# A change to a kernel

A Trainium2 kernel in raw Bass. Each change is traced through the code before it is run; then its result is given, and at the end why.

## The inputs

From the reference program:

~~~python
D_MODEL = 1024
BATCH = 1
SEQ = 512
DEPTH = 1
DEC_BATCH = 1
DEC_SEQ = 64
PAST_LEN = 128
CHUNK = 64
GLA_HEADS = 4
GLA_DK = D_MODEL // (2 * GLA_HEADS)
GLA_DV = D_MODEL // GLA_HEADS
GLA_RANK = 16
GLA_GATE_TAU = 16.0
DSA_HEADS = 8
DSA_KV_HEADS = 2
DSA_HEAD_DIM = 64
IDX_HEADS = 4
IDX_DIM = 64
IDX_SCALE = (IDX_HEADS * IDX_DIM) ** -0.5
TOPK_MAX = 256
QUERY_BLOCK = 128
FFN_DIM = 2816
CONV_W = 3
EPS = 1e-6
IN_SIZES = (GLA_HEADS * GLA_DK, GLA_HEADS * GLA_DK, GLA_HEADS * GLA_DV, GLA_RANK, GLA_HEADS * GLA_DV,
            DSA_HEADS * DSA_HEAD_DIM, DSA_KV_HEADS * DSA_HEAD_DIM, DSA_KV_HEADS * DSA_HEAD_DIM,
            IDX_HEADS * IDX_DIM, IDX_DIM, IDX_HEADS, 2 * D_MODEL)
D_IN = sum(IN_SIZES)
kernel_name = 'gla_dsa_convffn_stream_step'
_drawn_inputs = setup_inputs
def setup_inputs(seed: int = 0) -> dict:
    key = jax.random.key(seed)
    ks = jax.random.split(key, 24)
    nrm = jax.random.normal
    f32 = jnp.float32
    G, hd = DSA_KV_HEADS, DSA_HEAD_DIM
    def gain(k, n):
        return 1.0 + 0.02 * nrm(k, (DEPTH, n), f32)
    return {
        'x_prompt': nrm(ks[0], (BATCH, SEQ, D_MODEL), f32),
        'x_sample': nrm(ks[1], (DEC_BATCH, DEC_SEQ, D_MODEL), f32),
        'cache_k': nrm(ks[2], (DEPTH, DEC_BATCH, PAST_LEN, G, hd), f32),
        'cache_v': nrm(ks[3], (DEPTH, DEC_BATCH, PAST_LEN, G, hd), f32),
        'cache_k_idx': nrm(ks[4], (DEPTH, DEC_BATCH, PAST_LEN, IDX_DIM), f32),
        'state_gla': nrm(ks[5], (DEPTH, DEC_BATCH, GLA_HEADS, GLA_DK, GLA_DV), f32),
        'state_ffn_conv': nrm(ks[6], (DEPTH, DEC_BATCH, CONV_W - 1, 2 * FFN_DIM), f32),
        'attn_pre_norm': gain(ks[7], D_MODEL),
        'w_in': nrm(ks[8], (DEPTH, D_MODEL, D_IN), f32) * D_MODEL ** -0.5,
        'w_gla_gate_up': nrm(ks[9], (DEPTH, GLA_RANK, GLA_HEADS * GLA_DK), f32) * GLA_RANK ** -0.5,
        'b_gla_gate': 0.1 * nrm(ks[10], (DEPTH, GLA_HEADS * GLA_DK), f32),
        'gla_head_norm': gain(ks[11], GLA_DV),
        'w_branch_gla': nrm(ks[12], (DEPTH, GLA_HEADS * GLA_DV, D_MODEL), f32) * (GLA_HEADS * GLA_DV) ** -0.5,
        'w_branch_dsa': nrm(ks[13], (DEPTH, DSA_HEADS * hd, D_MODEL), f32) * (DSA_HEADS * hd) ** -0.5,
        'w_out': nrm(ks[14], (DEPTH, D_MODEL, D_MODEL), f32) * D_MODEL ** -0.5,
        'attn_post_norm': gain(ks[15], D_MODEL),
        'ffn_pre_norm': gain(ks[16], D_MODEL),
        'w_up': nrm(ks[17], (DEPTH, D_MODEL, 2 * FFN_DIM), f32) * D_MODEL ** -0.5,
        'conv_w': nrm(ks[18], (DEPTH, CONV_W, 2 * FFN_DIM), f32) * CONV_W ** -0.5,
        'conv_b': 0.02 * nrm(ks[19], (DEPTH, 2 * FFN_DIM), f32),
        'w_down': nrm(ks[20], (DEPTH, FFN_DIM, D_MODEL), f32) * FFN_DIM ** -0.5,
        'ffn_post_norm': gain(ks[21], D_MODEL),
    }
def setup_inputs(seed=0):
    import zlib
    import numpy as np
    out = dict(_drawn_inputs(seed))
    spreads = {}
    factors = {'gla_head_norm': 3.579,
     'attn_post_norm': 3.464,
     'ffn_pre_norm': 2.861,
     'conv_b': 3.493,
     'ffn_post_norm': 4.74}
    for name, (base, spread) in spreads.items():
        noise = np.random.default_rng([zlib.crc32(name.encode()), seed]).standard_normal(out[name].shape)
        drawn = base * np.exp(spread * noise) if base else spread * noise
        out[name] = __import__('jax').numpy.asarray(drawn.astype(out[name].dtype))
    for name, factor in factors.items():
        out[name] = (out[name] * factor).astype(out[name].dtype)
    return out
~~~

## The kernel

This version passes the check below. Parts that the changes do not touch are left out, as marked.

~~~python
from contextlib import ExitStack
import concourse.bass as bass
from concourse import mybir
F32 = mybir.dt.float32
F32R = mybir.dt.float32r
U32 = mybir.dt.uint32
ACT = mybir.ActivationFunctionType
ALU = mybir.AluOpType
P = 128
D = 1024
KD = D // P
SEQ = 512
DEC = 64
PAST = 128
T = DEC + SEQ
HALF = T // 2
# ... lines 17 to 20 left out
QH, KVH, HD = 8, 2, 64
# ... lines 22 to 25 left out
FFN = 2816
# ... lines 27 to 37 left out
CU = 2 + DEC + 2 + SEQ
# ... lines 39 to 51 left out
PANELS = [("kv", 0), ("kv", 1), ("iq", 0), ("aq", 0), ("aq", 1)]
PANELS += [(k, i) for k, n in (("gq", 2), ("gk", 2), ("gv", 4), ("gr", 4), ("ga", 4), ("gb", 4)) for i in range(n)]
BRANCH0 = len(PANELS)
# ... lines 55 to 68 left out
        self.first, self.last = first, last
# ... lines 70 to 84 left out
    return sum(j.last and 0 in j.tiles for j in JOBS[:JOBS.index(job) + 1])
# ... lines 86 to 89 left out
def plan_slots():
    slots, unit = [], 0
    def blocks(kind, which):
        nonlocal unit
        first = PANELS.index((kind, 0))
# ... lines 95 to 104 left out
    for p in range(4):
        for tt in range(TILES):
            ends = tt % 2 == 1 or tt == TILES - 1
            slots.append(Slot("gv", p, tt, PANELS.index(("gv", p)), tt == 0, tt == TILES - 1, unit, ends))
# ... lines 109 to 113 left out
    blocks("ga", range(8))
    blocks("gb", range(8))
# ... lines 116 to 118 left out
ATT_TILES = [1, 0, 2, 3, 4]
NATT = len(ATT_TILES) * QH
# ... lines 121 to 123 left out
ATT_SLOTS = [n for n, s in enumerate(SLOTS) if n >= AT_ATT and s.kind != "z"][:NATT + 4]
AT_GLA = ATT_SLOTS[-1] + 1
AT_NORM = AT_GLA + len(GLA_STEPS) + 2
# ... lines 127 to 141 stand in the diff
        aux.setdefault(s, []).append(op)
    put(2, ("keyt", 0))
# ... lines 144 to 150 left out
    for n, s in enumerate(ATT_SLOTS):
# ... lines 152 to 156 left out
    for h in range(GH):
        put(AT_NORM + 4 * h, ("square", h))
        put(AT_NORM + 4 * h + 2, ("norm", h))
        put(AT_NORM + 4 * h + 3, ("scale", h))
        put(AT_NORM + 4 * h + 5, ("gsplit", h))
    rounds = [(i, r) for i, tt in enumerate(IDX_TILES) for r in range((TOPK_S if tt == 0 else TOPK_P) // 8)]
    s = AT_IDX + 1
    n, room = 0, 0
    while n < len(rounds):
# ... lines 166 to 170 left out
            n += 1
        s += 1
# ... lines 173 to 179 stand in the diff
            put(n, ("soft", s_.i))
            put(n + 1, ("scan", s_.i))
# ... lines 182 to 194 left out
TAILS_BANK = 3
def seven(j):
# ... lines 197 to 204 stand in the diff
    return (i, 0) if r == 1 else (i - 1, 1)
POOL_SPLITS = [s.panel + 1 for s in SLOTS[8:AT_GLA - 12] if s.opens]
Z_UNIT = [s.unit for s in SLOTS if s.kind == "z"]
def layer_kernel(nc, A, O):
# ... lines 209 to 211 left out
    sums_dram = nc.dram_tensor("sums_scratch", (len(SAVED), P, 2048), F32, kind="Internal").ap()
    with ExitStack() as ctx:
        base = (nc.sbuf_base + 63) // 64 * 64
        def at(name, shape, dtype, offset):
            size = 4
            for d in shape[1:]:
                size *= d
            assert base + offset + size <= nc.sbuf_usable_end, name
            return nc.alloc_sbuf_tensor_at(name, shape, dtype, offset=base + offset)
        def sem(name):
            return ctx.enter_context(nc.semaphore(name))
        ps = ctx.enter_context(nc.psum_tensor("ps", [P, 8, 512], F32))
# ... lines 224 to 247 left out
        o1 = o + 38912
# ... lines 249 to 261 left out
        o2 = o1 + 29856
        aqt = at("aqt", [P, 4, T], F32, o2)
        state = at("state", [P, 2, GH, DV], F32, o2 + 9216)
        k_lo = at("k_lo", [P, KVH, PAST + T], F32R, o2 + 9216)
        tmp = at("tmp", [P, 3, T], F32, o2 + 17408)
        wgu_in = at("wgu_in", [P, GH * DK], F32, o2 + 17408)
        stage = at("stage", [P, 2, T], F32, o2 + 24320)
        gpre = at("gpre", [P, D], F32, o2 + 24320)
        junk = at("junk", [P, D], F32, o2 + 17408)
        o3 = o2 + 28928
        score = [at(f"score{i}", [P, width(tt)], F32, o3 + off)
                 for i, (tt, off) in enumerate(zip(IDX_TILES, (0, 768, 1792, 3328)))]
# ... lines 274 to 282 left out
        k_cross = at("k_cross", [P, GH, P], F32, o3 + 6144)
        q_tile = at("q_tile", [P, GH, P], F32, o3 + 8192)
# ... lines 285 to 291 stand in the diff
        ts_raw = at("ts_raw", [P, 4, 2, 4, HALF], F32, o)
        qhi = at("qhi", [P, 1536], F32R, o + 36864)
# ... lines 294 to 296 left out
        hb = at("hb", [P, 2, CU], F32, o + 53792)
        ca = at("ca", [P, CU], F32, o + 58432)
        p7 = at("p7", [P, 2, HALF], F32, o + 60768)
# ... lines 300 to 338 left out
        o_turned, o_ready = sem("o_turned"), sem("o_ready")
# ... lines 340 to 347 left out
        silu_loaded, ghi_ready, glo_ready, dhi_ready, dlo_ready = (
            sem("silu_loaded"), sem("ghi_ready"), sem("glo_ready"), sem("dhi_ready"), sem("dlo_ready"))
# ... lines 350 to 356 left out
        prod_done = {k: sem(f"product{k}_done") for k in range(1, 8)}
        y_seeded, z_seeded, p7_ready = sem("y_seeded"), sem("z_seeded"), sem("p7_ready")
# ... lines 359 to 366 stand in the diff
        taps_in, taps_done, conv_done = sem("taps_in"), sem("taps_done"), sem("conv_done")
        h_ready, rim_ready, gelu_ready, u_ready, uhi_ready, ulo_ready, tails_saved = (
# ... lines 369 to 372 left out
        out_ready, stored, y_stored = sem("out_ready"), sem("stored"), sem("y_stored")
        w_in, w_up, w_down = A["w_in"][0], A["w_up"][0], A["w_down"][0]
        def cols_of(w, c0, n, k0=0, k=KD):
            return w[k0 * P:(k0 + k) * P, c0:c0 + n].rearrange("(k p) c -> p k c", p=P)
        def up_loads(j, r):
            d = raw[:, r, :].rearrange("p (k n) -> p k n", n=P)
            a, b = (w_up[:, bass.ds(j * P + FFN * g, P)].rearrange("(k p) c -> p k c", p=P) for g in range(2))
            return [(d[:, 4:12, :], a), (d[:, 0:4, :], b[:, 0:4, :]), (d[:, 12:16, :], b[:, 4:8, :])]
        def panel_loads(p):
            kind, i = PANELS[p]
# ... lines 383 to 423 left out
        def a_quads(j, k0):
            return w_up[k0 * P:(k0 + 4) * P, bass.ds(j * P, P)].rearrange("(k p) c -> p k c", p=P)
        def b_quads(j, k0):
            return w_up[k0 * P:(k0 + 4) * P, bass.ds(j * P + FFN, P)].rearrange("(k p) c -> p k c", p=P)
        def order(i, r):
            return 2 * i + r - SEVEN0
        def wait_panel_used(eng, p):
# ... lines 431 to 435 left out
            elif p < OUT0:
                eng.wait_ge(unit_done, UNITS1 + 2 * (p - BRANCH0) + 2)
            elif UP0 <= p < DOWN0 and seven(p - UP0):
                eng.wait_ge(prod_done[3], p - UP0 - SEVEN0 + 1)
# ... lines 440 to 456 left out
        def _(sp):
# ... lines 458 to 460 left out
            def load(p):
                if p == DOWN0:
                    sp.wait_ge(a1_lo, SEVENS - 1)
                    sp.wait_ge(a2_lo, SEVENS - 1)
                    sp.wait_ge(b2_lo, SEVENS - 1)
                elif p == DOWN0 + 1:
                    sp.wait_ge(s13_lo, SEVENS)
                    sp.wait_ge(s24_lo, SEVENS)
                elif p >= 2:
# ... lines 470 to 503 stand in the diff
                if p == 1:
                    ck, cv = A["cache_k"][0, 0], A["cache_v"][0, 0]
# ... lines 506 to 517 left out
                    sp.wait_ge(b2_lo, order(i, -1))
                for d, s in up_loads(2 * i, up_slot(0)):
                    sp.dma_start(d, s).then_inc(raw_loaded[up_slot(0)], 16)
# ... lines 521 to 528 stand in the diff
                sp.dma_start(raw[:, up_slot(1), :], sums_dram[bass.ds(i - 2, 1)].rearrange("o p c -> p (o c)"))\
                    .then_inc(raw_loaded[up_slot(1)], 16)
            def quads(i):
# ... lines 532 to 534 left out
                sp.dma_start(d[:, 0:4, :], a_quads(j, 0)).then_inc(a1_loaded, 16)
                return d, j, s
            def more_quads(d, j, s):
                sp.wait_ge(prod_done[2], s)
                sp.dma_start(d[:, 4:8, :], a_quads(j, 4)).then_inc(a2_loaded, 16)
                sp.wait_ge(prod_done[4], s)
                sp.dma_start(d[:, 8:12, :], b_quads(j, 4)).then_inc(b2_loaded, 16)
# ... lines 542 to 554 left out
            sp.wait_ge(prod_done[3], SEVENS)
# ... lines 556 to 567 left out
            sp.wait_ge(stored, 16 * (8 + 2))
        @block.gpsimd
        def _(pool):
            chain = [0]
            def link(ins):
                chain[0] += 1
                ins.then_inc(pool_chain, 1)
                pool.wait_ge(pool_chain, chain[0])
# ... lines 576 to 591 left out
            link(nc.gpsimd.memset(restart[:, :], 1.0))
# ... lines 593 to 596 left out
            link(nc.gpsimd.memset(bias0[:, :], 0.0))
# ... lines 598 to 601 left out
            pool.dma_start(kp, k_idx[:, 1:TILES, 0:128]).then_inc(stored, 16)
            pool.dma_start(ip, k_idx[:, 1:TILES, 128:192]).then_inc(stored, 16)
            pool.dma_start(O["k_s"][0, 0].rearrange("s g d -> s (g d)"), k_idx[0:DEC, 0, 0:128]).then_inc(stored, 16)
            pool.dma_start(O["kidx_s"][0, 0], k_idx[0:DEC, 0, 128:192]).then_inc(stored, 16)
            pool.dma_start(vp, v_low[:, 1:TILES, 20:148]).then_inc(stored, 16)
            pool.dma_start(O["v_s"][0, 0].rearrange("s g d -> s (g d)"), v_low[0:DEC, 0, 20:148]).then_inc(stored, 16)
            def pool_split(p):
                pool.wait_ge(hi_ready, p + 1)
                if p - 1 not in POOL_SPLITS:
                    pool.wait_ge(lo_ready, p)
                for q in range(4):
# ... lines 613 to 618 stand in the diff
                    pool_split(slot.panel + 1)
                if slot.kind in ("gr", "ga", "gb") and slot.ends:
                    pool.wait_ge(unit_free[slot.unit % 2], slot.unit // 2 + 1)
                    dst = silu_dram[slot.i] if slot.kind == "gr" else gate_dram[slot.i + (8 if slot.kind == "gb" else 0)]
# ... lines 623 to 628 stand in the diff
                        nc.gpsimd.memset(state[:, 1, :, :], 0.0).then_inc(pads_zero, 1)
                    if op == "gla":
                        step, tt = GLA_STEPS[n]
                        if n == 0:
                            pool.wait_ge(o_ready, len(ATT_TILES))
# ... lines 634 to 636 left out
                        elif step == "a":
# ... lines 638 to 640 left out
                            nc.gpsimd.tensor_tensor(q_tile[:, :, CHUNK:P], gq[:, :, b:b + CHUNK],
                                                    ebl[:, :, 2 * tt - 1:2 * tt].to_broadcast([P, GH, CHUNK]), ALU.mult).then_inc(q_scaled, 1)
                        if step == "b" and tt + 1 < TILES:
# ... lines 644 to 646 left out
                            nc.gpsimd.tensor_tensor(k_left[:, :, 0:CHUNK], krem[:, :, a:b],
                                                    ebl[:, :, 2 * tt + 2:2 * tt + 3].to_broadcast([P, GH, CHUNK]), ALU.mult).then_inc(k_scaled, 1)
# ... lines 649 to 651 left out
                    if op == "square":
                        pool.wait_ge(gla_b, TILES)
                        if n == 0:
                            pool.wait_ge(state_ready, TILES)
                            pool.dma_start(O["gla_s"][0, 0].rearrange("h d v -> d h v"), state[:, 0, :, :]).then_inc(stored, 16)
                            pool.dma_start(O["gla_p"][0, 0].rearrange("h d v -> d h v"), state[:, 1, :, :]).then_inc(stored, 16)
# ... lines 658 to 677 left out
            pool.wait_ge(stored, 16 * 8)
# ... lines 679 to 706 left out
            def tails(i, r, sums):
                j = 2 * i + r
                for g, h in enumerate((ha, hb)):
# ... lines 710 to 714 left out
                    else:
                        pool.wait_ge(c22_ready, order(i, r) + 1)
# ... lines 717 to 738 left out
            pool.dma_start(O["conv_s"][0, 0].rearrange("j (b p) -> (j b) p", p=P), conv_rows[0:2 * nb, 0, :]).then_inc(stored, 16)
            pool.dma_start(O["conv_p"][0, 0].rearrange("j (b p) -> (j b) p", p=P), conv_rows[0:2 * nb, 1, :]).then_inc(stored, 16)
        @block.scalar
        def _(act):
            chain = [0]
            def link(ins):
                chain[0] += 1
                ins.then_inc(act_chain, 1)
                act.wait_ge(act_chain, chain[0])
# ... lines 748 to 766 left out
            def root(tt):
                nc.scalar.activation(rstd[:, tt:tt + 1], ssq[:, tt:tt + 1], ACT.Sqrt, scale=1.0 / D, bias=eps).then_inc(root_ready, 1)
# ... lines 769 to 791 left out
            def copy_unit(slot):
# ... lines 793 to 801 left out
                elif slot.kind == "gq":
                    nc.scalar.activation(feat(gq[:, i, :]), src, ACT.Copy, scale=DK ** -0.5).then_inc(free, 1)
# ... lines 804 to 832 left out
            def aux(op, n):
# ... lines 834 to 854 left out
                elif op == "isplit":
                    c = tok(IDX_TILES[n])
                    if n == 0:
                        act.wait_ge(unit_free[0], 1)
                        act.wait_ge(unit_free[1], 1)
                        act.wait_ge(stored, 16 * 6)
# ... lines 861 to 876 left out
                elif op == "att":
# ... lines 878 to 889 left out
                    if n < NATT:
                        w = width(ATT_TILES[n // QH])
                        act.wait_ge(masked, n + 1)
                        nc.scalar.activation(lg[:, n % 3, 0:w], lg[:, n % 3, 0:w], ACT.Exp, bias=negmax[:, n % 3:n % 3 + 1],
                                             scale=-1.0, accum_out=rowsum[:, n % 4:n % 4 + 1]).then_inc(probs_ready, 1)
# ... lines 895 to 897 left out
                    if m >= 0 and m % QH == QH - 1:
# ... lines 899 to 902 left out
                        nc.scalar.activation(aqt[:, :, tok(tt).start:tok(tt).start + k],
                                             ps[:, 4 + (n + 1) % 2, :].rearrange("p (b c) -> p b c", b=4)[:, :, 0:k], ACT.Copy).then_inc(o_ready, 1)
# ... lines 905 to 910 left out
                elif op == "decay":
                    z, a, b = tmp[:, 0, :], tmp[:, 1, :], tmp[:, 2, :]
                    act.wait_ge(diff_ready, n + 1)
                    nc.scalar.activation(b, b, ACT.Exp, scale=1.0 / TAU).then_inc(decay_exp, 1)
                    nc.scalar.activation(z, a, ACT.Exp, scale=1.0 / TAU).then_inc(decay_exp, 1)
# ... lines 916 to 918 left out
                    nc.scalar.activation(a, a, ACT.Exp, scale=-1.0 / TAU).then_inc(decay_exp, 1)
# ... lines 920 to 938 left out
                elif op == "norm":
                    act.wait_ge(norm_summed, n + 1)
                    if n >= 1:
                        act.wait_ge(head_out, n)
                    nc.scalar.activation(feat(tmp[:, 2, :]), ps[:, 4:6, 0:HALF], ACT.Sqrt, scale=1.0 / DV, bias=eps)\
# ... lines 944 to 955 stand in the diff
                    copy_unit(slot)
                for op, n in AUX.get(s, []):
# ... lines 958 to 965 left out
            def merged_hi(q):
                for m in range(2):
                    act.wait_ge(merged, 2 * q + m + 1)
                    nc.scalar.activation(xhi[:, bass.ds(2 * q + m, 1), :], tmp[:, m:m + 1, :], ACT.Copy, scale=0.5)\
                        .then_inc(mhi_ready, 1)
            split(BRANCH0 + 1)
            split(BRANCH0 + 2)
# ... lines 973 to 1021 left out
            second = slice(4 + HALF, CU)
# ... lines 1023 to 1039 left out
            def sums_hi(i, r, half):
                slot = up_slot(r)
                c = slice(1024 * half, 1024 * half + 1024)
                if r == 0:
                    act.wait_ge(bsum_ready, 4 * (i - 2) + 2 * half + 2)
# ... lines 1045 to 1053 left out
            def plain_rows(i, r, g):
# ... lines 1055 to 1061 left out
                nc.scalar.activation(h[:, r, 4 + DEC:4 + HALF], ps[:, pair, DEC:HALF], ACT.Copy)
                nc.scalar.activation(h[:, r, second], ps[:, pair + 1, 0:HALF], ACT.Copy).then_inc(h_ready, 1)
            def seed_y(i, r):
# ... lines 1065 to 1070 left out
                nc.scalar.activation(ps[:, b + 1, 0:HALF], ps[:, b, 0:HALF], ACT.Copy).then_inc(y_seeded, 1)
            def seed_z(i, r):
# ... lines 1073 to 1076 left out
                nc.scalar.activation(ps[:, b + 2, 0:HALF], ps[:, b + 1, 0:HALF], ACT.Copy).then_inc(z_seeded, 1)
            def seventh(i, r):
                b, s = 4 * (1 - r), order(i, r)
                act.wait_ge(prod_done[7], s + 1)
# ... lines 1081 to 1087 stand in the diff
                act.wait_ge(conv_done, 2 * (2 * i + r) - 3)
                act.wait_ge(tails_saved, 4 * (2 * i + r) - 6)
                nc.scalar.activation(ha[:, r, 2:2 + DEC], ps[:, b, 0:DEC], ACT.Copy)
                nc.scalar.activation(ha[:, r, 4 + DEC:4 + HALF], ps[:, b, DEC:HALF], ACT.Copy).then_inc(c11_ready, 1)
            def rows_12(i, r):
                b, s = 4 * (1 - r), order(i, r)
                act.wait_ge(prod_done[3], s + 1)
                nc.scalar.activation(ha[:, r, second], ps[:, b + 2, 0:HALF], ACT.Copy).then_inc(c12_ready, 1)
            def first_tap(i, r, g, sums):
                j, s = 2 * i + r, order(i, r)
                h, c = ((ha, ca), (hb, cb))[g]
                if not sums:
# ... lines 1100 to 1103 left out
                else:
                    act.wait_ge(c22_ready, s + 1)
# ... lines 1106 to 1108 left out
                nc.scalar.activation(c[:, 0:UW], h[:, r, 2:CU], ACT.Identity, scale=cw2[:, b], bias=cbias[:, b]).then_inc(taps_in, 1)
# ... lines 1110 to 1113 left out
            def token_hi(t):
                act.wait_ge(t_made, t + 1)
                nc.scalar.activation(ts[:, t, 0, :, :], ts_raw[:, t, 1, :, :], ACT.Copy).then_inc(t_hi, 1)
            def down_hi(g):
                k, c = DK_GROUPS[g]
                act.wait_ge(u_ready, k + c if g < 3 else KF)
                if g <= 2:
                    act.wait_ge((prod_done[6], prod_done[5], prod_done[4])[g], SEVENS)
# ... lines 1122 to 1228 left out
        def _(dve):
            chain = [0]
            def link(ins):
                chain[0] += 1
                ins.then_inc(dve_chain, 1)
                dve.wait_ge(dve_chain, chain[0])
            def split(p):
# ... lines 1236 to 1241 left out
                nc.vector.tensor_tensor(wlo[:, p % 2, 0:n], raw[:, p % 2, 0:n], whi[:, p % 2, 0:n].bitcast(F32),
                                        ALU.subtract).then_inc(lo_ready, 1)
            def feat(ap):
                return ap.rearrange("p (a b) -> p a b", a=2)
            def head(tt):
# ... lines 1247 to 1252 left out
                nc.vector.scalar_tensor_tensor(out=x_tok[0:k, tt, :], in0=x_tok[0:k, tt, :], scalar=rstd[0:k, c],
                                               in1=gpre[0:k, :], op0=ALU.mult, op1=ALU.mult).then_inc(xn_ready, 1)
            def rest(tt):
                for kh in range(2):
# ... lines 1257 to 1260 left out
                    nc.vector.tensor_tensor(xlo[:, 4 * kh:4 * kh + 4, c], ps[:, 5 + t % 3, :].rearrange("p (k c) -> p k c", k=4)[:, :, 0:k],
                                            xhi[:, 4 * kh:4 * kh + 4, c].bitcast(F32), ALU.subtract).then_inc(xlo_ready, 1)
# ... lines 1263 to 1290 left out
            def aux(op, n):
# ... lines 1292 to 1309 left out
                elif op == "isplit":
# ... lines 1311 to 1315 left out
                    nc.vector.tensor_tensor(q_split[0:64, f + 1:f + IH:2, :], iqt[64:128, :, c],
                                            q_split[64:128, f + 1:f + IH:2, :].bitcast(F32), ALU.subtract).then_inc(q_ready, 1)
# ... lines 1318 to 1343 left out
                elif op == "att":
                    if n < NATT:
# ... lines 1346 to 1353 left out
                        nc.vector.tensor_tensor_reduce(out=lg[:, n % 3, 0:w], in0=ps[:, 4 + n % 2, 0:w], in1=bias[:, 0:w],
                                                       scale=-HD ** -0.5, scalar=3.0e38, op0=ALU.add, op1=ALU.min,
                                                       accum_out=negmax[:, n % 3:n % 3 + 1]).then_inc(masked, 1)
                    m = n - 3
                    if 0 <= m < NATT:
# ... lines 1359 to 1365 left out
                        nc.vector.tensor_scalar(otok[:, HD * h:HD * h + HD], ps[:, 7, HD * g:HD * g + HD],
                                                rinv[:, m % 2:m % 2 + 1], None, ALU.mult).then_inc(o_scaled, 1)
                    if n % 4 == 3 and n + 5 < NATT:
                        query_lo(n // QH + 1, n % QH // 4)
                elif op == "scan":
# ... lines 1371 to 1375 left out
                    nc.vector.tensor_tensor(b.rearrange("p (n c) -> p n c", c=CHUNK),
                                            ac[:, :, CHUNK - 1:CHUNK].to_broadcast([P, NCH, CHUNK]), ac, ALU.subtract).then_inc(diff_ready, 1)
                elif op == "apply":
                    z, a, b = tmp[:, 0, :], tmp[:, 1, :], tmp[:, 2, :]
                    dve.wait_ge(decay_exp, 3 * n + 1)
                    nc.vector.tensor_tensor(krem[:, n, :], gk[:, n, :], b, ALU.mult).then_inc(decay_used, 1)
                    dve.wait_ge(decay_exp, 3 * n + 2)
                    nc.vector.tensor_tensor(gq[:, n, :], gq[:, n, :], z, ALU.mult).then_inc(decay_used, 1)
                    dve.wait_ge(decay_exp, 3 * n + 3)
                    nc.vector.tensor_tensor(gk[:, n, :], gk[:, n, :], a, ALU.mult).then_inc(decay_used, 1)
# ... lines 1386 to 1401 left out
                elif op == "square":
                    dve.wait_ge(sq_made, n + 1)
                    nc.vector.tensor_tensor(tmp[:, 0, :], tmp[:, 0, :], tmp[:, 1, :], ALU.add).then_inc(sq_ready, 1)
                elif op == "scale":
                    rs = tmp[:, 2, :]
                    dve.wait_ge(head_root, n + 1)
                    link(nc.vector.reciprocal(rs, rs))
                    dve.wait_ge(silu_loaded, 16 * (n + 1))
                    for d in range(2):
                        y = got[:, 2 * n + d, :]
                        link(nc.vector.tensor_tensor(y, y, rs, ALU.mult))
                        ins = nc.vector.scalar_tensor_tensor(out=y, in0=y, scalar=gnh[:, d:d + 1], in1=silu_in[:, d, :],
                                                             op0=ALU.mult, op1=ALU.mult)
                    ins.then_inc(head_out, 1)
                elif op == "gsplit":
# ... lines 1417 to 1432 stand in the diff
            for s, slot in enumerate(SLOTS):
                if slot.kind == "gr" and slot.ends:
# ... lines 1435 to 1437 left out
                    nc.vector.scalar_tensor_tensor(out=st, in0=st, scalar=1.0, in1=ps[:, pair:pair + 2, 0:HALF],
                                                   op0=ALU.add, op1=ALU.mult).then_inc(unit_free[slot.unit % 2], 1)
                for op, n in AUX.get(s, []):
# ... lines 1441 to 1443 left out
            def branch_split(q, g):
                slot, n = branch_ring(g + 1)
                dve.wait_ge(hi_ready, BRANCH0 + 2 * q + g + 2)
                nc.vector.tensor_tensor(wlo[:, slot, 0:n], raw[:, slot, 0:n], whi[:, slot, 0:n].bitcast(F32), ALU.subtract)\
                    .then_inc(lo_ready, 1)
            def merge(q, first=False):
                for g in range(2):
                    branch_split(q, g)
                    for m in range(2):
# ... lines 1453 to 1465 left out
                        if g == 1:
                            dve.wait_ge(unit_free[b], (UNITS1 + m) // 2 + 2 * q + 2)
                            f = tmp[:, m, :]
                            nc.vector.tensor_tensor(f, f, tmp[:, 2, :], ALU.add).then_inc(merged, 1)
# ... lines 1470 to 1479 left out
            def wide_copy(job, t, y, gain, low, first):
# ... lines 1481 to 1484 left out
                if tt == 0:
                    dve.wait_ge(sample_low, sample_order(job))
                    nc.vector.tensor_tensor(y[0:k, 0, c], src, low[0:k, 512:1024], ALU.add).then_inc(sample_summed, 1)
                    src = y[0:k, 0, c]
                dve.wait_ge(wide_squared, wide_order(job, t))
                nc.vector.tensor_tensor(y[0:k, tt, c], src, gain[0:k, c], ALU.mult).then_inc(wide_free, 1)
                if first:
                    h = 2 * tt + job.n
                    nc.vector.tensor_scalar(wfirst[0:k, tt:tt + 1], wsq[0:k, h:h + 1], 1.0 / D, EPS, ALU.mult, ALU.add).then_inc(first_half, 1)
# ... lines 1494 to 1498 left out
            def residual(tt, copied):
                k = rows(tt)
                row_scale(tt, 0, copied)
                nc.vector.scalar_tensor_tensor(out=x_re[0:k, tt, :], in0=y_tok[0:k, tt, :], scalar=wsum[0:k, tt:tt + 1],
                                               in1=x_re[0:k, tt, :], op0=ALU.mult, op1=ALU.add).then_inc(x1_ready, 1)
            def second_norm(tt):
# ... lines 1505 to 1509 left out
                nc.vector.scalar_tensor_tensor(out=xn_tok[0:k, tt % 2, :], in0=x_re[0:k, tt, :], scalar=rstd[0:k, tt:tt + 1],
                                               in1=gffn[0:k, :], op0=ALU.mult, op1=ALU.mult).then_inc(xn2_ready, 1)
            def second_lo(tt):
                k = rows(tt)
                for kh in range(2):
                    c = slice(tok(tt).start, tok(tt).start + k)
                    dve.wait_ge(x2hi_ready, 2 * tt + kh + 1)
                    nc.vector.tensor_tensor(xlo[:, 4 * kh:4 * kh + 4, c],
                                            ps[:, TURN_BANKS[tt][kh], :].rearrange("p (k c) -> p k c", k=4)[:, :, 0:k],
                                            xhi[:, 4 * kh:4 * kh + 4, c].bitcast(F32), ALU.subtract).then_inc(x2lo_ready, 1)
            dve.wait_ge(posts_loaded, 32)
            closed = 0
            for what, *n in OUT_PLAN:
# ... lines 1523 to 1531 left out
                elif what == "norm":
# ... lines 1533 to 1535 left out
            first, second = slice(0, HALF), slice(4 + HALF, CU)
            b11, b12, b21, b22 = (x_all[:, 4 * k:4 * k + 4, HALF * t:HALF * t + HALF] for k in range(2) for t in range(2))
            t2, t1, t3, t4 = (ts_raw[:, t, 1, :, :] for t in range(4))
            def token_lo(t):
                dve.wait_ge(t_hi, t + 1)
                nc.vector.tensor_tensor(ts[:, t, 1, :, :], ts_raw[:, t, 1, :, :], ts[:, t, 0, :, :].bitcast(F32), ALU.subtract)\
                    .then_inc(t_lo, 1)
            def plain_split(i, r):
                slot = up_slot(r)
                dve.wait_ge(hi_ready, UP0 + 2 * i + r + 1)
                nc.vector.tensor_tensor(wlo[:, slot, :], raw[:, slot, :], whi[:, slot, :].bitcast(F32), ALU.subtract).then_inc(lo_ready, 1)
            slot0 = up_slot(0)
            b1, a1, a2, b2 = (raw[:, slot0, 512 * b:512 * b + 512] for b in range(4))
            s1, s3, s2, s4 = (bsum[:, slot0, 512 * b:512 * b + 512] for b in range(4))
            def block_sums(i, half):
                if half == 0:
                    dve.wait_ge(raw_loaded[slot0], up_loaded(i, 0))
                    if isinstance(i, int) and i == 2:
                        dve.wait_ge(unit_done, UNITS2 + plain_rows_done(1, 0, 1))
# ... lines 1555 to 1566 stand in the diff
                src = raw[:, slot0, 512 * q + 512:512 * q + 1024] if r == 0 else qraw[:, c]
                nc.vector.tensor_tensor(qlo[:, c], src, qhi[:, c].bitcast(F32), ALU.subtract).then_inc((a1_lo, a2_lo, b2_lo)[q], 1)
            def sums_lo(i, r, half):
                slot = up_slot(r)
                c = slice(1024 * half, 1024 * half + 1024)
                dve.wait_ge((s13_hi, s24_hi)[half], order(i, r) + 1)
                src = bsum[:, slot, c] if r == 0 else raw[:, slot, c]
                nc.vector.tensor_tensor(wlo[:, slot, c], src, whi[:, slot, c].bitcast(F32), ALU.subtract).then_inc((s13_lo, s24_lo)[half], 1)
            def rows_22(i, r):
                b, s = 4 * (1 - r), order(i, r)
                dve.wait_ge(prod_done[5], s + 1)
# ... lines 1578 to 1589 stand in the diff
                h, c = ((ha, ca), (hb, cb))[g]
                b = bass.ds(j + KF * g, 1)
                dve.wait_ge(taps_in, 2 * j + g + 1)
                dve.wait_ge(rim_ready, 2 * j + g + 1)
                cc, hr = c[:, 0:UW], h[:, r, :]
                nc.vector.scalar_tensor_tensor(out=cc, in0=hr[:, 1:CU - 1], scalar=cw1[:, b], in1=cc, op0=ALU.mult, op1=ALU.add)\
                    .then_inc(taps_done, 1)
                dve.wait_ge(taps_done, 2 * j + g + 1)
                nc.vector.scalar_tensor_tensor(out=cc, in0=hr[:, 0:CU - 2], scalar=cw0[:, b], in1=cc, op0=ALU.mult, op1=ALU.add)\
                    .then_inc(conv_done, 1)
            def gated(i, r):
# ... lines 1601 to 1603 left out
                nc.vector.tensor_tensor(u_all[:, bass.ds(j, 1), :], ca[:, 0:UW].rearrange("p (o c) -> p o c", o=1),
                                        cb[:, :].rearrange("p (o c) -> p o c", o=1), ALU.mult).then_inc(u_ready, 1)
# ... lines 1606 to 1645 left out
            def down_lo(g):
                k, c = DK_GROUPS[g]
                dve.wait_ge(uhi_ready, g + 1)
                nc.vector.tensor_tensor(us[:, k:k + c, 0:DEC], u_all[:, k:k + c, 0:DEC], us[:, k:k + c, DEC:2 * DEC].bitcast(F32), ALU.subtract)
# ... lines 1650 to 1660 stand in the diff
            conv(0, 0, 1)
            gated(0, 0)
# ... lines 1663 to 1673 left out
            block_sums(2, 0)
            block_sums(2, 1)
# ... lines 1676 to 1686 left out
            for q, job in enumerate(DOWN_JOBS):
# ... lines 1688 to 1691 left out
                if job.last:
                    for t in range(TILES):
# ... lines 1694 to 1696 left out
                        if job.n == 1:
# ... lines 1698 to 1700 left out
                            nc.vector.scalar_tensor_tensor(out=y2_tok[0:k, t, :], in0=y2_tok[0:k, t, :], scalar=wsum[0:k, t:t + 1],
                                                           in1=x1_back[t % 4][0:k, :], op0=ALU.mult, op1=ALU.add).then_inc(out_ready, 1)
        @block.tensor
        def _(pe):
# ... lines 1705 to 2010 left out
            b11, b21, b22 = ((xhi[:, k, t], xlo[:, k, t]) for k, t in ((slice(0, 4), a), (slice(4, 8), a), (slice(4, 8), b)))
            t2, t1, t3, t4 = ((ts[:, t, 0, :, :], ts[:, t, 1, :, :]) for t in range(4))
# ... lines 2013 to 2077 left out
def kernel(**inputs):
# ... lines 2079 to 2083 left out
    for name in _INS:
        a = np.ascontiguousarray(inputs[name])
        arrays[f"in_{name}"] = a
        A[name] = nc.dram_tensor(f"in_{name}", a.shape, F32, kind="ExternalInput").ap()
# ... lines 2088 to 2092 left out
~~~

## The check

Each version is built for the chip and then run in the instruction-level simulator with its race detector on. The run must end, and the outputs must be finite and agree with the reference within bounds. A version can fail by a data race, a semaphore race, a deadlock, NaN or inf, wrong values, a read of memory that it has not written, or a refusal by the build. The simulator fills memory that was never written with NaN and refuses most reads of bytes that still belong to an earlier tile.

## Change 1, to the kernel above

~~~diff
--- before.py
+++ after.py
@@ -127,15 +127,7 @@
 SEVEN0 = 4
 SEVENS = KF - SEVEN0
 SAVED = [j for j in range(SEVEN0, KF) if j % 2]
-SAVED_BUFFER = [0, 1, 0, 1, 0, 2, 3, 2, 3]
-SAVED_SLOT = [62, 63, 66, 67, 71, 81, 85, 92, 95]
-SAVED_MOVES = {PANELS.index(("ga", 0)): [("in", 0), ("in", 1)],
-               PANELS.index(("ga", 1)): [("out", 0), ("in", 2), ("out", 1), ("in", 3)],
-               PANELS.index(("ga", 2)): [("out", 2), ("in", 4), ("out", 3)],
-               PANELS.index(("ga", 3)): [("out", 4)],
-               PANELS.index(("gb", 0)): [("in", 5), ("in", 6)],
-               PANELS.index(("gb", 2)): [("out", 5), ("in", 7), ("out", 6), ("in", 8)],
-               BRANCH0: [("out", 7)], BRANCH0 + 1: [("out", 8)]}
+SUM_SLOTS = [8, 14, 20, 26, 32, 38, 44, 50]
 def plan_aux():
     aux = {}
     def put(s, op):
@@ -173,7 +165,7 @@
         if n:
             j = rounds[n - 1][0]
             assert IDX_TILES[j] not in ATT_TILES or s <= ATT_SLOTS[QH * ATT_TILES.index(IDX_TILES[j])], (s, j)
-    for k, s in enumerate(SAVED_SLOT):
+    for k, s in enumerate(SUM_SLOTS):
         put(s, ("sums", k))
     for n, s_ in enumerate(SLOTS):
         if s_.kind == "z":
@@ -197,8 +189,6 @@
     return j >= SEVEN0
 def splits(p):
     return p + 1 if p < DOWN0 else p + 1 - SEVENS
-def saved_turn(k):
-    return sum(b % 2 == SAVED_BUFFER[k] % 2 for b in SAVED_BUFFER[:k + 1])
 def plain_rows_done(i, r, g):
     return 2 * (2 * i + r) + g + 1
 def preceding(i, r):
@@ -285,7 +275,6 @@
         dlo = at("dlo", [P, 4, T], F32R, o3)
         silu_in = at("silu_in", [P, 2, T], F32, o3 + 10240)
         y_tok = at("y_tok", [P, TILES, D], F32, o)
-        saved = [at(f"saved{b}", [P, 2048], F32, off) for b, off in enumerate((o1 + 9216, o1 + 17408, o2, o2 + 8192))]
         xn_tok = at("xn_tok", [P, 2, D], F32, o3)
         bsum = at("bsum", [P, 2, 2048], F32, 32768)
         ts = at("ts", [P, 4, 2, 4, HALF], F32R, o)
@@ -359,8 +348,7 @@
         a1_loaded, a2_loaded, b2_loaded = sem("a1_loaded"), sem("a2_loaded"), sem("b2_loaded")
         a1_hi, a2_hi, b2_hi, s13_hi, s24_hi = sem("a1_hi"), sem("a2_hi"), sem("b2_hi"), sem("s13_hi"), sem("s24_hi")
         a1_lo, a2_lo, b2_lo, s13_lo, s24_lo = sem("a1_lo"), sem("a2_lo"), sem("b2_lo"), sem("s13_lo"), sem("s24_lo")
-        saved_in, saved_out = [sem("saved_in0"), sem("saved_in1")], [sem("saved_out0"), sem("saved_out1")]
-        saved_summed = sem("saved_summed")
+        sums_made = sem("sums_made")
         c11_ready, c12_ready, c21_ready, c22_ready = sem("c11_ready"), sem("c12_ready"), sem("c21_ready"), sem("c22_ready")
         x_all_ready, t_made, t_hi, t_lo = sem("x_all_ready"), sem("t_made"), sem("t_hi"), sem("t_lo")
         bsum_ready = sem("bsum_ready")
@@ -470,34 +458,11 @@
                     sp.wait_ge(lo_ready, splits(p - 2))
                 for d, s in panel_loads(p):
                     sp.dma_start(d, s).then_inc(raw_loaded[p % 2], 16)
-            def saved_load(k):
-                b, j = SAVED_BUFFER[k], SAVED[k]
-                if k == 0:
-                    sp.wait_ge(o_ready, len(ATT_TILES))
-                if k == 5:
-                    sp.wait_ge(dlo_ready, 1)
-                    sp.wait_ge(stored, 16 * 8)
-                if saved_turn(k) > 1:
-                    sp.wait_ge(saved_out[b % 2], 16 * (saved_turn(k) - 1))
-                d = saved[b][:, :].rearrange("p (k n) -> p k n", n=P)
-                sp.dma_start(d[:, 0:4, :], b_quads(j, 4)).then_inc(saved_in[b % 2], 16)
-                sp.dma_start(d[:, 4:8, :], b_quads(j, 0)).then_inc(saved_in[b % 2], 16)
-                sp.dma_start(d[:, 8:12, :], a_quads(j, 0)).then_inc(saved_in[b % 2], 16)
-                sp.dma_start(d[:, 12:16, :], a_quads(j, 4)).then_inc(saved_in[b % 2], 16)
-            def saved_store(k):
-                b = SAVED_BUFFER[k]
-                sp.wait_ge(saved_summed, 4 * k + 4)
-                sp.dma_start(sums_dram[k], saved[b][:, :]).then_inc(saved_out[b % 2], 16)
             load_x(0)
             sp.dma_start(gpre[:, :], A["attn_pre_norm"][0].partition_broadcast(P)).then_inc(gpre_loaded, 16)
             load_x(1)
             for p in range(UP0 + SEVEN0):
                 load(p)
-                for what, k in SAVED_MOVES.get(p, ()):
-                    if what == "in":
-                        saved_load(k)
-                    else:
-                        saved_store(k)
                 if p == 0:
                     for tt in range(2, TILES):
                         load_x(tt)
@@ -521,8 +486,7 @@
             def saved_sums(i):
                 if isinstance(i, int) and i == 2:
                     sp.wait_ge(lo_ready, UP0 + 4)
-                    sp.wait_ge(saved_out[0], 16 * 5)
-                    sp.wait_ge(saved_out[1], 16 * 4)
+                    sp.wait_ge(sums_made, 16 * 26)
                 else:
                     sp.wait_ge(s13_lo, order(i, 0))
                     sp.wait_ge(s24_lo, order(i, 0))
@@ -613,6 +577,40 @@
                     c = slice(512 * q, 512 * q + 512)
                     ins = nc.gpsimd.tensor_tensor(wlo[:, p % 2, c], raw[:, p % 2, c], whi[:, p % 2, c].bitcast(F32), ALU.subtract)
                 ins.then_inc(lo_ready, 1)
+            def odd_panels(row0, k):
+                r = slice((row0[1] + k) * P, (row0[1] + k + 1) * P)
+                c = FFN * row0[0] + SEVEN0 * P
+                return w_up[r, c:c + SEVENS * P].rearrange("p (j two c) -> p j two c", two=2, c=P)[:, :, 1, :]
+            a1_w, a2_w, b1_w, b2_w = (0, 0), (0, 4), (1, 0), (1, 4)
+            s1_at, s3_at, s2_at, s4_at = 0, 1, 2, 3
+            def sum_of(quad, k=None):
+                c = slice(512 * quad, 512 * quad + 512) if k is None else slice(512 * quad + P * k, 512 * quad + P * k + P)
+                return sums_dram[:, :, c].rearrange("j p c -> p j c")
+            def first_term(quad, w):
+                for k in range(4):
+                    pool.dma_start(sum_of(quad, k), odd_panels(w, k)).then_inc(sums_made, 16)
+            def more_terms(quad, w):
+                for k in range(4):
+                    pool.dma_start(sum_of(quad, k), odd_panels(w, k), accum_op=ALU.add).then_inc(sums_made, 16)
+            def block_sums(n):
+                if n >= 2:
+                    pool.wait_ge(sums_made, 16 * {2: 4, 3: 8, 4: 16, 5: 17, 6: 21, 7: 22}[n])
+                if n == 0:
+                    first_term(s1_at, b2_w)
+                elif n == 1:
+                    first_term(s3_at, a1_w)
+                elif n == 2:
+                    more_terms(s1_at, b1_w)
+                elif n == 3:
+                    more_terms(s3_at, b1_w)
+                elif n == 4:
+                    pool.dma_start(sum_of(s2_at), sum_of(s3_at)).then_inc(sums_made, 16)
+                elif n == 5:
+                    more_terms(s2_at, b2_w)
+                elif n == 6:
+                    pool.dma_start(sum_of(s4_at), sum_of(s2_at)).then_inc(sums_made, 16)
+                else:
+                    more_terms(s4_at, a2_w)
             staged = 0
             for s, slot in enumerate(SLOTS):
                 if slot.opens and slot.panel + 1 in POOL_SPLITS:
@@ -623,6 +621,8 @@
                     pool.dma_start(dst, stage[:, staged % 2, :]).then_inc(stage_saved[staged % 2], 16)
                     staged += 1
                 for op, n in AUX.get(s, []):
+                    if op == "sums":
+                        block_sums(n)
                     if op == "past":
                         pool.wait_ge(logits_done, NATT)
                         pool.dma_start(state[:, 0, :, :], A["state_gla"][0, 0].rearrange("h d v -> d h v")).then_inc(past_loaded, 16)
@@ -944,12 +944,9 @@
                         .then_inc(head_root, 1)
                 elif op == "gsplit":
                     act.wait_ge(head_out, n + 1)
-                    if n == 0:
-                        act.wait_ge(saved_out[0], 16 * 3)
                     nc.scalar.activation(ghi[:, 2 * n:2 * n + 2, :], got[:, 2 * n:2 * n + 2, :], ACT.Copy).then_inc(ghi_ready, 1)
                 elif op == "dsplit":
                     act.wait_ge(stored, 16 * 6)
-                    act.wait_ge(saved_out[1], 16 * 2)
                     nc.scalar.activation(dhi[:, :, :], aqt[:, :, :], ACT.Copy).then_inc(dhi_ready, 1)
             for s, slot in enumerate(SLOTS):
                 if slot.ends:
@@ -1081,7 +1078,7 @@
                 if not (isinstance(i, int) and i == 2):
                     act.wait_ge(c21_ready, s - 1)
                     act.wait_ge(c22_ready, s - 1)
-                nc.scalar.activation(p7[:, r, :], ps[:, b + 3, 0:HALF], ACT.Copy).then_inc(p7_ready, 1)
+                nc.scalar.activation(p7[:, r, :], ps[:, b + 3, 0:HALF], ACT.Copy, scale=-1.0).then_inc(p7_ready, 1)
             def rows_11(i, r):
                 b, s = 4 * (1 - r), order(i, r)
                 act.wait_ge(prod_done[2], s + 1)
@@ -1417,16 +1414,6 @@
                     dve.wait_ge(ghi_ready, n + 1)
                     nc.vector.tensor_tensor(glo[:, 2 * n:2 * n + 2, :], got[:, 2 * n:2 * n + 2, :],
                                             ghi[:, 2 * n:2 * n + 2, :].bitcast(F32), ALU.subtract).then_inc(glo_ready, 1)
-                elif op == "sums":
-                    b = saved[SAVED_BUFFER[n]]
-                    s1, s3, s2, s4 = (b[:, 512 * i:512 * i + 512] for i in range(4))
-                    dve.wait_ge(saved_in[SAVED_BUFFER[n] % 2], 64 * saved_turn(n))
-                    nc.vector.tensor_tensor(s1, s3, s1, ALU.add).then_inc(saved_summed, 1)
-                    nc.vector.tensor_tensor(s3, s2, s3, ALU.subtract).then_inc(saved_summed, 1)
-                    dve.wait_ge(saved_summed, 4 * n + 1)
-                    nc.vector.tensor_tensor(s2, s1, s2, ALU.subtract).then_inc(saved_summed, 1)
-                    dve.wait_ge(saved_summed, 4 * n + 3)
-                    nc.vector.tensor_tensor(s4, s4, s2, ALU.subtract).then_inc(saved_summed, 1)
                 elif op == "dsplit":
                     dve.wait_ge(dhi_ready, 1)
                     nc.vector.tensor_tensor(dlo[:, :, :], aqt[:, :, :], dhi[:, :, :].bitcast(F32), ALU.subtract).then_inc(dlo_ready, 1)
@@ -1555,12 +1542,12 @@
                     else:
                         dve.wait_ge(prod_done[3], order(i, -1))
                     nc.vector.tensor_tensor(s1, b1, b2, ALU.add).then_inc(bsum_ready, 1)
-                    nc.vector.tensor_tensor(s3, a1, b1, ALU.subtract).then_inc(bsum_ready, 1)
+                    nc.vector.tensor_tensor(s3, a1, b1, ALU.add).then_inc(bsum_ready, 1)
                 else:
                     dve.wait_ge(bsum_ready, 4 * i - 7)
-                    nc.vector.tensor_tensor(s2, s1, a1, ALU.subtract).then_inc(bsum_ready, 1)
+                    nc.vector.tensor_tensor(s2, s1, a1, ALU.add).then_inc(bsum_ready, 1)
                     dve.wait_ge(bsum_ready, 4 * i - 5)
-                    nc.vector.tensor_tensor(s4, a2, s2, ALU.subtract).then_inc(bsum_ready, 1)
+                    nc.vector.tensor_tensor(s4, a2, s2, ALU.add).then_inc(bsum_ready, 1)
             def quad_lo(i, r, q):
                 c = slice(512 * q, 512 * q + 512)
                 dve.wait_ge((a1_hi, a2_hi, b2_hi)[q], order(i, r) + 1)
@@ -1578,12 +1565,12 @@
                 dve.wait_ge(p7_ready, s + 1)
                 dve.wait_ge(conv_done, 2 * (2 * i + r) - 2)
                 dve.wait_ge(tails_saved, 4 * (2 * i + r) - 4)
-                nc.vector.tensor_tensor(hb[:, r, second], ps[:, b + 2, first], p7[:, r, :], ALU.add).then_inc(c22_ready, 1)
+                nc.vector.tensor_tensor(hb[:, r, second], p7[:, r, :], ps[:, b + 2, first], ALU.subtract).then_inc(c22_ready, 1)
             def rows_21(i, r):
                 b, s = 4 * (1 - r), order(i, r)
                 dve.wait_ge(prod_done[4], s + 1)
-                nc.vector.tensor_tensor(hb[:, r, 2:2 + DEC], ps[:, b + 1, 0:DEC], p7[:, r, 0:DEC], ALU.add)
-                nc.vector.tensor_tensor(hb[:, r, 4 + DEC:4 + HALF], ps[:, b + 1, DEC:HALF], p7[:, r, DEC:HALF], ALU.add)\
+                nc.vector.tensor_tensor(hb[:, r, 2:2 + DEC], p7[:, r, 0:DEC], ps[:, b + 1, 0:DEC], ALU.subtract)
+                nc.vector.tensor_tensor(hb[:, r, 4 + DEC:4 + HALF], p7[:, r, DEC:HALF], ps[:, b + 1, DEC:HALF], ALU.subtract)\
                     .then_inc(c21_ready, 1)
             def conv(i, r, g):
                 j = 2 * i + r
@@ -1650,11 +1637,11 @@
                 nc.vector.tensor_tensor(ulo[:, k:k + c, :], u_all[:, k:k + c, DEC + 2:UW], uhi[:, k:k + c, :].bitcast(F32), ALU.subtract)\
                     .then_inc(ulo_ready, 1)
             dve.wait_ge(x_all_ready, 2 * TILES)
-            link(nc.vector.tensor_tensor(t1, b12, b11, ALU.subtract))
-            nc.vector.tensor_tensor(t2, b22, t1, ALU.subtract).then_inc(t_made, 2)
+            link(nc.vector.tensor_tensor(t1, b11, b12, ALU.subtract))
+            nc.vector.scalar_tensor_tensor(out=t2, in0=t1, scalar=-1.0, in1=b22, op0=ALU.mult, op1=ALU.subtract).then_inc(t_made, 2)
             nc.vector.tensor_tensor(t3, b22, b12, ALU.subtract).then_inc(t_made, 1)
             dve.wait_ge(t_made, 2)
-            nc.vector.tensor_tensor(t4, b21, t2, ALU.subtract).then_inc(t_made, 1)
+            nc.vector.scalar_tensor_tensor(out=t4, in0=t2, scalar=-1.0, in1=b21, op0=ALU.mult, op1=ALU.subtract).then_inc(t_made, 1)
             dve.wait_ge(pads_zero, 10)
             conv(0, 0, 0)
             plain_split(1, 0)
~~~

### Trace

1. The hunks, in order.
- Constants: `SAVED_BUFFER`, `SAVED_SLOT` and `SAVED_MOVES` go, and `SUM_SLOTS` (8 entries) comes.
- `plan_aux` puts ("sums", 0..7) at those slots. `saved_turn` goes.
- The four SBUF tensors `saved` go.
- Semaphores `saved_in`, `saved_out` and `saved_summed` go, and `sums_made` comes.
- SP: `saved_load`, `saved_store` and the moves go. `saved_sums` waits `sums_made` at 16*26.
- Pool: DMAs with `accum_op` build `sums_dram`.
- ACT: the `saved_out` waits in gsplit and dsplit go. p7 is copied with scale -1.
- DVE: the "sums" op goes. The signs of `block_sums`, `rows_22`, `rows_21`, t1, t2 and t4 change.

2. Are the weight sums in DRAM the same as those made by DVE?
- Quad s1 gets b2, then b1 is added: b1+b2.
- s3 gets a1, then b1: a1+b1.
- s2 is a copy of s3 plus b2: a1+b1+b2.
- s4 is a copy of s2 plus a2.
- DVE now makes s1=b1+b2, s3=a1+b1, s2=s1+a1 and s4=a2+s2. The two agree.

3. Does the product algebra survive? The old form with b replaced by -b gives s1=-(b1+b2), s3=a1+b1, s2=-(a1+b1+b2) and s4=a2+a1+b1+b2. So the new s1 and s2 are negated against that form, and so is the plain b2 operand.
- New t1 = b11-b12 = -old t1.
- New t2 = -t1-b22 = old t1 - b22 = -old t2.
- t3 is unchanged.
- New t4 = -t2-b21 = old t2 - b21 = -old t4.
- Products s1·t1, s2·t2 and b2·t4 each have two flipped signs, while s3·t3, s4·b22, a1·b11 and a2·b21 have none.
- The result is the old product set for (a, -b). The a rows are right and the b rows come out negated.
- `rows_22` computes p7 - ps with p7 = -P7, which is -(P7+ps). That restores the sign. `rows_21` does the same in both pieces.

The PE lines that place the products are left out. The printed t order matches `t2, t1, t3, t4` on both sides.

4. Operand legality of the new forms.
- `rows_22` has one PSUM input and one SBUF input, as before, with the order swapped.
- The t2 form reads ts_raw and x_all, both in SBUF on all partitions starting at 0.
- t2 needs t1, and `link` waits for it. t4 needs t2, and `dve.wait_ge(t_made, 2)` precedes it. Could t3's +1 supply part of that 2? It could give only 1 without t2's 2, so a count of 2 needs t2. That wait is also unchanged.

5. DRAM shapes. `odd_panels` takes rows (row0[1]+k)*128 and columns from 2816g+512, 18*128 = 2304 wide, ending at 2816(g+1). The rearrange gives [128, 9, 2, 128], and index 1 gives [128, 9, 128]: panels 5, 7, ..., 21, which is `SAVED`. `sum_of(quad, k)` is [128, 9, 128]. The copies in n = 4 and n = 6 are [128, 9, 512] on both sides. Everything stays within 9 x 128 x 2048. The last dim is contiguous and 512 bytes long. Accumulation is issued from Pool, and the Trainium skill's DMA page makes it SWDGE only. No destination element is named twice within a DMA.

6. Removed waits. The gsplit and dsplit waits guarded glo and dhi against the `saved` buffers laid over o1 and o2. With the buffers gone, no access remains for them to order. SP's waits inside `saved_load` go with their DMAs. In DVE's aux, "sums" now matches no printed branch, so nothing happens there.

7. Total count. The DMAs are 4 (n=0), 4 (n=1), 4 (n=2), 4 (n=3), 1, 4, 1 and 4, which is 26. SP waits 16*26 = 416, the full total, so its read of `sums_dram` follows every write. Pool waits only on its own earlier DMAs, so these waits make no cycle.

8. Pool's intermediate waits, by hand.
- n=0 (slot 8) issues 4 DMAs into s1, a possible +64.
- n=1 (slot 14) issues 4 DMAs into s3 with no wait, another +64. Up to 128 increments are then possible.
- n=2 (slot 20) waits `sums_made` >= 16*4 = 64, then accumulates b1 onto s1.

Which increments can meet 64? The intended ones are the four of n=0. But the four of n=1 are in flight on the same semaphore, and nothing between slots 8 and 20 waits on n=0's completion. The Trainium skill's DMA page says SDMA engines finish independently and that a wait sized for an earlier DMA can be filled by a later one's early completions. It also says that data written by one DMA is ordered for the next only once the full increment has arrived. So 64 can be reached with part of n=0 from some engines and part of n=1 from others.

9. Consequence at n=2. An accumulate reads its destination and writes it later. If an s1 write of n=0 has not landed, the sum uses old bytes or is overwritten. The chance in time is small, since slots separate the issues, but no ordering closes it.

10. n=3 waits 16*8 = 128 with 12 DMAs issued, up to 192. The four of n=2 can stand in for part of n=1, and s3 is then accumulated upon. The same fault appears again. n=4 waits 16*16 with exactly 16 issued, n=5 waits 17 of 17, n=6 waits 21 of 21, and n=7 waits 22 of 22. Those four are whole totals and sound.

11. Do nearby printed waits show the contrast? `stage_saved[staged % 2]` and the old `saved_in[b % 2]` use one semaphore per slot in flight. `sums_made` is one for the stream. Pool's other waits at slots 8 to 20 (`hi_ready`, `lo_ready`) depend on SP loads and compute, not on `sums_made`.

12. Weighing. Signs, shapes and the final count hold. The unclosed place is `{2: 4, 3: 8, ...}`: the waits of n=2 and n=3 can be met by increments of other DMAs. Values in the simulator would probably come out right, so the race detector is the likely first objection, as a wait that different increments can meet. The resulting unordered s1 access is the second reading of the same fault. The forecast is a semaphore race, with some chance that the detector treats the Pool queue as ordered.

Verdict before the run: it fails with a semaphore race (chance of passing: 30 in 100).

### Result

The version failed with a semaphore race.

~~~text
SemaphoreRace: Pool (I-441) waits for semaphore $219 sums_made >= 64, which can be met by Pool (I-417) (incremented it to 16), Pool (I-418) (incremented it to 32), Pool (I-419) (incremented it to 48), Pool (I-420) (incremented it to 64) and also by Pool (I-426) (incremented it to 80), Pool (I-427) (incremented it to 96), Pool (I-428) (incremented it to 112), Pool (I-429) (incremented it to 128): on hardware the wait may pass after either.
~~~

## Trying a fix

Step 8: the `sums_made` >= 64 wait is n=2's, I-417 to I-420 are n=0's four DMAs, and I-426 to I-429 n=1's. Waiting for all eight before n=2 closes it. It also cures step 10, because n=2's increments then follow the eight that n=3 counts.

~~~diff
--- before.py
+++ after.py
@@ -595,5 +595,5 @@
             def block_sums(n):
                 if n >= 2:
-                    pool.wait_ge(sums_made, 16 * {2: 4, 3: 8, 4: 16, 5: 17, 6: 21, 7: 22}[n])
+                    pool.wait_ge(sums_made, 16 * {2: 8, 3: 8, 4: 16, 5: 17, 6: 21, 7: 22}[n])
                 if n == 0:
                     first_term(s1_at, b2_w)
~~~

At n=2 exactly eight DMAs are issued, so 128 names them all. At n=3 the same 128 is already reached, and n=2's increments come after the counted ones. The later waits stay whole totals, and no wait depends on later Pool work, so no cycle arises. The remaining risk is a second fault: an ordering once supplied by the removed `saved` waits, or a sign in left-out product lines. Chance of passing: 77 in 100.

The patched version passed the check.

The run confirms that the patch clears this check; it was not run on a chip. The patch cures the fault: n=2 now starts after all eight first-term DMAs. By the code, the unchanged n=3 wait of 128 is safe too and adds no further order; no run tested that argument alone. Given up is the overlap of n=2's accumulates on s1 with n=1's writes to s3.

## Why change 1 failed

The Trainium skill's DMA page decides it: SDMA engines finish independently, so DMAs in flight on one semaphore can fill each other's count. Before the change DVE made the sums, waiting on full `saved_in` counts and on `saved_summed` between dependent operations. On a chip the sums in `sums_dram` could come out wrong: by that page, a plain write landing between an accumulate's read and its write is lost. No run shows how often that would happen.

The trace in hindsight. The forecast was right, and step 8 decided it. One detail is false, and the verdict does not rest on it: step 5 gives the last dim as 512 bytes, which holds for the 128-column pieces, while in the copies of n=4 and n=6 it is 512 fp32 values, 2048 bytes. Step 10's second fault at n=3 stood in the failing version. In the patched version its wait is still smaller than the 192 issued, but n=2's increments are ordered after the eight that it counts, so it is safe. Step 3's pairing of products rested on left-out PE lines, and steps 8 and 11 took on trust that no left-out Pool line waits for n=0; the message bears this out for n=2. Step 9's small chance in time was a guess. The patched version, which keeps the signs, shapes and final count, settles the doubt over step 3 for the simulator; it says nothing about the timing guessed in step 9.

To carry over. When several groups of DMAs share one completion semaphore, compare each wait with the total issued before it; a smaller wait can be met by a later group's engines, unless that group is itself ordered after the counted increments or after the wait, so alone it does not show that the earlier group has landed.
